# A change to a kernel

A Trainium2 kernel in raw Bass. Each change is traced through the code before it is run; then its result is given, and at the end why.

## The inputs

From the reference program:

~~~python
D_MODEL = 2048
BATCH = 1
SEQ = 256
DEPTH = 1
DEC_BATCH = 8
DEC_SEQ = 4
PAST_LEN = 1024
PAGE_SIZE = 128
HEAD_DIM = 128
A_GROUPS = ((128, 1), (512, 4), (2048, 16))
A_HPG = 2
A_HEADS = A_HPG * len(A_GROUPS)
A_QBLK = 128
B_HEADS = 4
B_BLOCK = 256
B_TOPK = 3
B_QBLK = 128
C_CHUNK = 128
C_GROUPS = 4
C_GROUP_DIM = 128
C_WIDTH = C_GROUPS * C_GROUP_DIM
D_WINDOWS = (2, 4, 8, 16)
D_GROUP_DIM = 128
D_WIDTH = len(D_WINDOWS) * D_GROUP_DIM
D_STATE = max(D_WINDOWS) - 1
D_FF = 5632
CONV_W = 3
REL_BUCKETS = 32
REL_MAX_EXACT = 16
REL_MAX_DIST = 2048
N_BIAS_HEADS = A_HEADS + B_HEADS
N_BRANCH = 4
EPS = 1e-6
NEG = -1e30
A_W = A_HEADS * HEAD_DIM
A_OUT = A_HPG * HEAD_DIM
B_W = B_HEADS * HEAD_DIM
OFF_AQ = 0
OFF_AK = OFF_AQ + A_W
OFF_AV = OFF_AK + A_W
OFF_BQ = OFF_AV + A_W
OFF_BK = OFF_BQ + B_W
OFF_BV = OFF_BK + B_W
OFF_C = OFF_BV + B_W
OFF_D = OFF_C + 2 * C_WIDTH
OFF_G = OFF_D + D_WIDTH
N_IN = OFF_G + N_BRANCH * D_MODEL
~~~

The reference program's inputs, by name, type and shape:

~~~text
x_prompt: float32 [1, 256, 2048]
x_sample: float32 [8, 4, 2048]
cache_win0: float32 [1, 8, 128, 2, 2, 128]
cache_win1: float32 [1, 8, 512, 2, 2, 128]
cache_win2: float32 [1, 8, 1024, 2, 2, 128]
cache_k: float32 [1, 80, 128, 4, 128]
cache_v: float32 [1, 80, 128, 4, 128]
page_table: int32 [8, 8]
state_pool: float32 [1, 8, 15, 512]
state_conv: float32 [1, 8, 2, 11264]
rel_bias_table: float32 [32, 10]
norm_mix_pre: float32 [1, 2048]
w_in: float32 [1, 2048, 13568]
c_ln_g: float32 [1, 512]
c_ws: float32 [1, 4, 128, 128]
c_bs: float32 [1, 4, 128]
d_w: float32 [1, 4, 128, 128]
d_scale: float32 [1, 512]
p_a: float32 [1, 256, 2048]
p_b: float32 [1, 512, 2048]
p_c: float32 [1, 512, 2048]
p_d: float32 [1, 512, 2048]
w_o: float32 [1, 2048, 2048]
norm_mix_post: float32 [1, 2048]
norm_ffn_pre: float32 [1, 2048]
w_up: float32 [1, 2048, 11264]
conv_w: float32 [1, 3, 11264]
conv_b: float32 [1, 11264]
w_down: float32 [1, 5632, 2048]
norm_ffn_post: float32 [1, 2048]
~~~

## The kernel

This version passes the check below. Parts that the changes do not touch are left out, as marked.

~~~python
from contextlib import ExitStack
import numpy as np
import concourse.bass as bass
from concourse import mybir
F32 = mybir.dt.float32
F32R = mybir.dt.float32r
I32 = mybir.dt.int32
ALU = mybir.AluOpType
ACT = mybir.ActivationFunctionType
AX = mybir.AxisListType
P = 128
D_MODEL, KC = 2048, 16
# ... lines 13 to 16 left out
A_HEADS, B_HEADS, HPG = 6, 4, 2
N_HEADS = A_HEADS + B_HEADS
# ... lines 19 to 35 left out
SEG = 4
UNIT_COLS = 512
N_RAW, N_SPLIT = 4, 2
N_UROW = 6
# ... lines 40 to 51 left out
        self.sem, self.known, self.key = sem, known, key
        self.n, self.round = 0, None
    def step(self, name, by=1):
        self.n += by
        self.known[self.key, name] = (self.n, self.round)
        return by
# ... lines 58 to 63 left out
    def at(self, name, i=None, back=0):
        n, loop = self.known.get((self.key, name), (1, None))
        if loop is None:
            return n
        per = self.known.get((self.key, "per", loop), 0)
        n -= back * per
        assert n >= 0, (self.key, name)
        return n if i is None else i * per + n
# ... lines 72 to 108 left out
def build(nc, known, d, o, ctx):
# ... lines 110 to 112 left out
    CH = TOK * 4
    R_XN = base
    R_Z = R_XN + 2 * KC * CH
    R_RAW = R_Z + 49152
    R_SPLIT = R_RAW + N_RAW * 8192
    R_M = R_SPLIT + 2 * N_SPLIT * 8192
    R_VTOK = R_M + N_O * CH
    R_U = R_VTOK + 2 * 1280 * 4 + 256
    R_SMALL = R_M + 2 * KC * CH
# ... lines 122 to 129 left out
        at = small[0]
        small[0] += (n + 31) // 32 * 32
        return sb(name, shape, dt, at)
    xn_hi = sb("xn_hi", [P, KC, TOK], F32R, R_XN)
    xn_lo = sb("xn_lo", [P, KC, TOK], F32R, R_XN + KC * CH)
    Z = sb("Z", [P, N_MIX, TOK], F32, R_Z)
    w_raw = [sb(f"w_raw{s}", [P, SEG, UNIT_COLS], F32, R_RAW + 8192 * s) for s in range(N_RAW)]
    w_hi = [sb(f"w_hi{s}", [P, SEG, UNIT_COLS], F32R, R_SPLIT + 8192 * s) for s in range(N_SPLIT)]
    w_lo = [sb(f"w_lo{s}", [P, SEG, UNIT_COLS], F32R, R_SPLIT + 8192 * (N_SPLIT + s)) for s in range(N_SPLIT)]
    x_nat = sb("x_nat", [P, 3, D_MODEL], F32, R_Z)
    xw = sb("xw", [P, KC, TOK], F32, R_Z + 3 * D_MODEL * 4)
    sq_n = sb("sq_n", [P, 2, 4, 512], F32, R_SPLIT + 8192 * N_SPLIT)
    sq_s = sb("sq_s", [NS, D_MODEL], F32, R_SPLIT + 8192)
    oh_prompt = sb("oh_prompt", [33, 4, 384], F32, R_Z + 3 * D_MODEL * 4 + KC * CH)
    x_T = sb("x_T", [P, KC, TOK], F32, R_M)
    prow = sb("prow", [88, 4, P], F32, R_M + KC * CH)
    nrow = sb("nrow", [72, P], F32, R_M + KC * CH + 2048)
    tabx = sb("tabx", [33, N_HEADS, P], F32, R_M + KC * CH + 2560)
    urow = sb("urow", [P, N_UROW, 384], F32, R_U)
    U = sb("U", [P, N_HEADS, 256], F32, R_U)
# ... lines 150 to 184 left out
    M_hi = sb("M_hi", [P, KC, TOK], F32R, R_M)
    M_lo = sb("M_lo", [P, KC, TOK], F32R, R_M + KC * CH)
    m_T = sb("m_T", [P, KC, TOK], F32, R_Z)
    x1 = sb("x1", [P, KC, TOK], F32, R_Z + KC * CH)
    hist_c = sb("hist_c", [P, 2 * FC, 16], F32, R_Z + 2 * KC * CH)
    crow = sb("crow", [P, 11, P], F32, R_Z + 2 * KC * CH + 2 * FC * 64)
# ... lines 191 to 203 left out
    gains = keep("gains", [P, 72])
# ... lines 205 to 207 left out
    tab = keep("tab", [33, N_HEADS])
    tab2 = keep("tab2", [65, N_HEADS])
# ... lines 210 to 234 left out
    NORM = {"mix_pre": 0, "mix_post": 16, "ffn_pre": 32, "ffn_post": 48, "c_ln": 64, "d_scale": 68}
    ps = nc.alloc_psum_tensor("ps", [P, 8, 512], F32)
    u_dram = nc.dram_tensor("u_dram", [N_HEADS, P, 384], F32)
    x_dram = nc.dram_tensor("x_dram", [P, KC, TOK], F32)
# ... lines 239 to 243 left out
    act = Count(sem("act_done"), known, "act")
    dve = Count(sem("dve_done"), known, "dve")
    pool = Count(sem("pool_done"), known, "pool")
    landed = {k: sem(f"landed_{k}") for k in
              ["prow", "nrow", "tab", "tab2", "oh_prompt", "x", "u", "x_saved", "hist", "ws", "dw", "small", "pages",
               "oh_sample", "x_back", "crow"]}
    x_landed = [sem(f"x_landed{q}") for q in range(4)]
    u_stored = [sem(f"u_stored{s}") for s in range(N_UROW)]
# ... lines 252 to 259 left out
    hi_ready, lo_ready, unit_done = sem("hi_ready"), sem("lo_ready"), sem("unit_done")
# ... lines 261 to 280 left out
    for h in range(B_HEADS):
        for m in range(2):
            units.append(([(Q_B + h, K_B + h, A_HEADS + h, A_HEADS + h)], 2 + h, m))
# ... lines 284 to 293 left out
    def unit_no(u0, per, i, j):
        if isinstance(i, int):
            return u0 + per * i + j, (u0 + per * i + j) // N_RAW, j % N_RAW, j % N_SPLIT
        return i * per + (u0 + j), i * (per // N_RAW) + (u0 + j) // N_RAW, j % N_RAW, j % N_SPLIT
    def ffn_unit(i, j):
        if isinstance(i, int) and i == 0:
            return unit_no(U_FFN, 12, 0, j)
        return unit_no(U_FFN - 4, 12, i, j)
    @block.sync
    def _(sp):
        sp.dma_start(x_nat[0:NS, 2, :], d["x_sample"].rearrange("n t c -> (n t) c")).then_inc(landed["x"], 16)
# ... lines 305 to 308 left out
        for name, dst, src in (
                ("nrow", nrow[0:16, :], d["norm_mix_pre"][0].rearrange("(c p) -> c p", p=P)),
                ("nrow", nrow[16:32, :], d["norm_mix_post"][0].rearrange("(c p) -> c p", p=P)),
                ("nrow", nrow[32:48, :], d["norm_ffn_pre"][0].rearrange("(c p) -> c p", p=P)),
                ("nrow", nrow[48:64, :], d["norm_ffn_post"][0].rearrange("(c p) -> c p", p=P)),
                ("nrow", nrow[64:68, :], d["c_ln_g"][0].rearrange("(c p) -> c p", p=P)),
                ("nrow", nrow[68:72, :], d["d_scale"][0].rearrange("(c p) -> c p", p=P)),
                ("tab", tab[0:32, :], d["rel_bias_table"])):
            sp.dma_start(dst, src).then_inc(landed[name], 16)
        def load(no, src):
            u, _, slot, _ = no
            if not isinstance(u, int) or u >= N_RAW:
                need = u - (N_RAW - 1)
                if not isinstance(need, int):
                    need = sp.snap(sp.to_reg(need))
                    sp.wait_ge(landed["x"], 16)
                sp.wait_ge(lo_ready, need)
            sp.dma_start(w_raw[slot][:, 0:src.shape[1], 0:src.shape[2]], src).then_inc(w_landed[slot], 16)
        def rows(w, r0, k, c0, n=UNIT_COLS):
            return w[bass.ds(r0, k * P), bass.ds(c0, n)].rearrange("(k p) c -> p k c", p=P)
        w_in, w_up, w_down = d["w_in"][0], d["w_up"][0], d["w_down"][0]
        def mix_group(i, h, g):
            for j in range(4):
                load(unit_no(4, 8, i, 4 * h + j), rows(w_in, j * 512, SEG, g * UNIT_COLS))
        for j in range(4):
            load(unit_no(0, 8, 0, j), rows(w_in, j * 512, SEG, 0))
        for name, dst, src in (
# ... lines 336 to 339 left out
                ("oh_prompt", oh_prompt[:, :, :], d["c_prompt"].rearrange("b (g i) -> b g i", g=4)),
# ... lines 341 to 346 left out
            sp.dma_start(dst, src).then_inc(landed[name], 16)
# ... lines 348 to 350 left out
        for s in range(N_UROW):
            sp.wait_ge(u_stored[s], 16 * len(range(s, N_HEADS, N_UROW)))
        sp.dma_start(U[:, :, :], bass.AP(u_dram.ap().tensor, P - 1, [[383, P], [P * 384, N_HEADS], [1, 256]]))\
            .then_inc(landed["u"], 16)
        for j in range(4):
            load(unit_no(36, 8, 0, j), rows(w_in, j * 512, SEG, 9 * UNIT_COLS))
        for j in range(4):
            load(unit_no(40, 8, 0, j), rows(w_in, j * 512, SEG, 10 * UNIT_COLS, 256))
# ... lines 359 to 361 left out
        for m in range(2):
            sp.wait_ge(act.sem, act.at(("k_tok", m)))
            sp.wait_ge(dve.sem, dve.at(("v_tok", m)))
            for g in range(3):
                if g == 0 and m == 0:
                    continue
# ... lines 368 to 393 left out
        for row, dst, n in ((0, 0, 32), (0, 32, 32), (32, 64, 1)):
            sp.dma_start(oh_sample[dst:dst + n, :], d["c_sample"][row:row + n, :]).then_inc(landed["oh_sample"], 16)
# ... lines 396 to 405 left out
        def value_loads(n, half):
            if half:
                sp.wait_ge(pe.sem, pe.at(("pv_b0", n)))
            elif n:
# ... lines 410 to 423 left out
        def gate_load(v):
            if v < N_GATE:
                i, b, j = v // 16, v // 4 % 4, v % 4
                load(unit_no(U_MIX, 16, 0, v), rows(w_in, j * 512, SEG, i * UNIT_COLS + (OFF_G + b * D_MODEL)))
            elif v < N_GATE + N_PROJ:
                i, b = (v - N_GATE) // 4, v % 4
                load(unit_no(U_MIX, 16, 0, v), rows(d["p_" + "abcd"[b]][0], 0, P_CHUNKS[b], i * UNIT_COLS))
# ... lines 431 to 434 left out
        sp.wait_ge(pe.sem, pe.at(("S", NA - 1)))
        sp.wait_ge(dve.sem, dve.at(("oc", 2)))
        sp.wait_ge(pool.sem, pool.at("z_own"))
        sp.wait_ge(landed["pages"], 16)
# ... lines 439 to 473 left out
        with sp.Fori(0, 2) as i:
            for g in range(2):
                for j in range(4):
                    load(unit_no(U_GATE, 8, i, 4 * g + j), rows(d["w_o"][0], j * 512, SEG, i * 1024 + g * UNIT_COLS))
        def up(i):
            for v in range(2):
                for j in range(4):
                    load(ffn_unit(i, 4 * v + j), rows(w_up, j * 512, SEG, i * UNIT_COLS + v * D_FF))
        def down(i):
            for j in range(4):
                load(ffn_unit(i, 8 + j if not (isinstance(i, int) and i == 11) else j),
                     rows(w_down, i * 512 - 512, SEG, j * UNIT_COLS))
# ... lines 486 to 510 left out
    def _(e):
# ... lines 512 to 553 left out
        e.wait_ge(landed["oh_sample"], 48)
# ... lines 555 to 576 left out
        e.dma_start(x1[:, :, :], x_dram.ap()).then_inc(landed["x_back"], 16)
        for c in range(8):
            rows_in = d["state_conv"][0].rearrange("n t c -> (n t) c")
            e.dma_start(crow[16 * c:16 * c + 16, :, :],
                        bass.AP(rows_in.tensor, rows_in.offset + c * P, [[2 * D_FF, 16], [8 * P, 11], [1, P]]))\
                .then_inc(landed["crow"], 16)
        e.wait_ge(landed["x_back"], 16)
# ... lines 584 to 608 left out
    def _(e):
        def hi(no, k=SEG, n=UNIT_COLS):
            u, r, slot, s = no
            e.wait_ge(w_landed[slot], r * 16 + 16)
            if not isinstance(u, int) or u >= N_SPLIT:
                e.wait_ge(unit_done, u - 1)
            e.activation(w_hi[s][:, 0:k, 0:n], w_raw[slot][:, 0:k, 0:n], ACT.Copy).then_inc(hi_ready, 1)
        def squares(tag, src, sq, q, ready):
            for s, v in ready:
                e.wait_ge(s, v)
            e.activation(sq[:, q], src[:, 4 * q:4 * q + 4, :], ACT.Square).then_inc(act.sem, act.step((tag, "sq", q)))
        def norm_hi(c, n):
            e.wait_ge(dve.sem, dve.at(("mix_pre", "w", c + n - 1)))
            e.activation(xn_hi[:, c:c + n, :], xw[:, c:c + n, :], ACT.Copy).then_inc(act.sem, act.step(("mix_pre", "hi", c)))
        e.wait_ge(pool.sem, pool.at("col1"))
        e.activation(col[0:1, 15:16], ones[0:1, 0:1], ACT.Sqrt).then_inc(act.sem, act.step("first_root"))
# ... lines 625 to 644 stand in the diff
        for c, n in FIRST[3:5]:
            norm_hi(c, n)
        def bias_rows(h0, h1):
            for h in range(h0, h1):
# ... lines 649 to 655 stand in the diff
                e.dma_start(u_dram.ap()[h], urow[:, h % N_UROW, :]).then_inc(u_stored[h % N_UROW], 16)
        def z_out(g, side, n, done):
            e.wait_ge(unit_done, done)
            e.activation(Z[:, bass.ds(g * 4, n), :], ps[:, 4 * side:4 * side + n, 0:TOK], ACT.Copy).then_inc(z_copied, 1)
# ... lines 660 to 677 stand in the diff
        e.wait_ge(unit_done, U_MIX)
        e.dma_start(ws_nat[:, :, :], d["c_ws"][0].rearrange("g t s -> t g s")).then_inc(landed["ws"], 16)
        e.wait_ge(lo_ready, U_MIX)
        e.dma_start(dw[:, :, :], d["d_w"][0].rearrange("g c e -> c g e")).then_inc(landed["dw"], 16)
        e.dma_start(hist_rows[:, :], d["state_pool"][0].rearrange("n j c -> (n j) c")).then_inc(landed["hist"], 16)
        e.wait_ge(z_copied, 11)
        e.activation(Z[:, U_C:X_D, :], Z[:, U_C:X_D, :], ACT.Gelu_apprx_tanh).then_inc(act.sem, act.step("gelu"))
        for m in range(3):
            n = P if m < 2 else NS
            e.wait_ge(pe.sem, pe.at(("tok", 2 * m)))
            e.activation(k_tok[0:n, m, :], view(ps, n, 0, [[1, 1280]]), ACT.Copy)\
                .then_inc(act.sem, act.step(("k_tok", m)))
        e.wait_ge(dve.sem, dve.at("xc"))
# ... lines 691 to 694 left out
        e.activation(ws_T[:, :, :], view(ps, P, 6 * 512, [[P, 4], [1, P]]), ACT.Copy)\
            .then_inc(act.sem, act.step("ws_T"))
        e.wait_ge(pe.sem, pe.at("xdT"))
        e.activation(xd_rows[0:HIST, 0, :], ps[0:HIST, 7, :], ACT.Copy).then_inc(act.sem, act.step("xd_prompt"))
        e.activation(xd_rows[:, 1, :], ps[0:NS, 3, :], ACT.Copy).then_inc(act.sem, act.step("xd_own"))
        e.wait_ge(landed["x_saved"], 16)
        def scaled_d(c):
            e.wait_ge(pe.sem, pe.at(("dy", c)))
            e.activation(O[:, 10 + c, :], ps[:, 5 - c % 2, 0:TOK], ACT.Identity,
                         scale=gains[:, NORM["d_scale"] + c:NORM["d_scale"] + c + 1])\
                .then_inc(act.sem, act.step(("od", c)))
        def prompt_out(k):
            groups, oc, m = units[k]
            e.wait_ge(pe.sem, pe.at(("PV", k)))
            e.activation(O[:, oc, m * P:m * P + P], ps[:, value_bank(k), 384:512], ACT.Copy)\
# ... lines 710 to 713 left out
            e.wait_ge(dve.sem, dve.at(("nm", k)))
            e.activation(view(Lp, P, lp, [[1, n]]), view(Lp, P, lp, [[1, n]]), ACT.Exp, bias=col[:, c:c + 1],
                         accum_out=col[:, 3 + c:4 + c]).then_inc(act.sem, act.step(("E", k)))
        exponentials(0)
        for k, (groups, oc, m) in enumerate(units):
            _, lp, _, at = room(k)
            n = len(groups) * (m + 1) * P
            if k:
                prompt_out(k - 1)
            if k >= NA - 1 and k + 1 < NU:
                exponentials(k + 1)
            e.wait_ge(pe.sem, pe.at(("PT", k)))
            e.activation(view(PTp, P, lp, [[1, n]]), view(ps, P, at, [[1, n]]), ACT.Copy)\
# ... lines 727 to 735 stand in the diff
        def gate_hi(v):
            if v < N_GATE + N_PROJ:
                hi(unit_no(U_MIX, 16, 0, v), k=SEG if v < N_GATE else P_CHUNKS[v % 4])
            elif v < N_GATE + N_PROJ + 2:
                hi(unit_no(U_GATE, 8, 0, v - N_GATE - N_PROJ))
        def sigmoid(g):
            e.wait_ge(unit_done, U_MIX + 4 * g + 4)
            if g:
                e.wait_ge(sig_saved, 16 * g)
            e.activation(sig[:, :, :], ps[:, 4:8, 0:TOK], ACT.Sigmoid).then_inc(sig_ready, 1)
        def even_keys(n, q):
            e.wait_ge(keys_turned, 8 * n + q + 1)
            e.activation(kt_b[:, q % 4, :], ps[:, 0, :], ACT.Copy).then_inc(keys_even, 1)
        def probs_b(n):
            e.wait_ge(pe.sem, pe.at(("ptb", n)))
            e.activation(pt_b[:, 0:8, :, 0:NT], view(ps, P, 2 * 512, [[16, 8], [NT, B_HEADS], [1, NT]]), ACT.Copy)\
                .then_inc(act.sem, act.step(("pt_b0", n)))
            e.activation(pt_b[0:NS, 8, :, 0:NT], view(ps, NS, 2 * 512 + P, [[NT, B_HEADS], [1, NT]]), ACT.Copy)\
# ... lines 754 to 772 left out
        def near_keys(n):
            e.wait_ge(pe.sem, pe.at(("kTa", 0, n)))
            e.activation(kt_1[:, 0, :], ps[:, 0, :], ACT.Copy).then_inc(act.sem, act.step(("kt_a", 0, n)))
        def far_keys(n):
            e.wait_ge(pe.sem, pe.at(("kTa", 2, n)))
            e.activation(kt_2[:, :, :, :], view(ps, P, 0, [[256, HPG], [P, 2], [1, P]]), ACT.Copy)\
                .then_inc(act.sem, act.step(("kt_a", 2, n)))
        gate_hi(0)
        for k in range(2):
            e.wait_ge(pe.sem, pe.at(("bias_b", k)))
            e.activation(bias_b[:, 512 * k:512 * k + 512], ps[:, 4 + k, :], ACT.Copy)\
# ... lines 784 to 786 left out
        for v in range(N_GATE):
# ... lines 788 to 791 left out
            if v == N_GATE - 2:
                e.wait_ge(dve.sem, dve.at(("o", NB - 1)))
                for h in range(2):
                    e.activation(O_hi[:, 7 * h:7 * h + 7, :], O[:, 7 * h:7 * h + 7, :], ACT.Copy)\
# ... lines 796 to 821 left out
        for p in range(N_PROJ):
            gate_hi(N_GATE + p + 2)
            if p % 4 == 3:
                e.wait_ge(merged_f, p // 4 + 1)
                e.activation(M_hi[:, p - 3:p + 1, :], acc[:, :, :], ACT.Copy).then_inc(merged_hi, 1)
# ... lines 827 to 833 left out
        def high_chunks(c0, c1):
            for c in range(c0, c1):
                g = NORM["ffn_pre"] + c
                e.wait_ge(dve.sem, dve.at(("x1", max(a for a, _ in CHUNKS if a <= c))))
                e.activation(xn_hi[:, c, :], x1[:, c, :], ACT.Identity, scale=gains[:, g:g + 1])\
                    .then_inc(act.sem, act.step(("ffn_pre", "hi", c)))
# ... lines 840 to 845 left out
        for n in range(2, 17):
            hi(unit_no(U_GATE, 8, 0, n))
            if n % 4 == 1:
                g = n // 4 - 1
                out_squares(g)
                for c in range(4):
                    k = NORM["mix_post"] + 4 * g + c
                    e.activation(m_T[:, 4 * g + c, :], ps[:, 4 * (g % 2) + c, 0:TOK], ACT.Identity,
                                 scale=gains[:, k:k + 1]).then_inc(m_copied, 1)
        out_squares(3)
        hi(ffn_unit(0, 1))
        col_root("mix_post")
        e.wait_ge(pe.sem, pe.at("histc"))
        e.activation(view(hist_c, P, 0, [[1, 1408]]), view(ps, P, 0, [[1, 1408]]), ACT.Copy)\
            .then_inc(act.sem, act.step("hist_c"))
        high_chunks(0, 8)
        hi(ffn_unit(0, 2))
        high_chunks(8, 12)
        hi(ffn_unit(0, 3))
        high_chunks(12, 16)
        def act_high(i):
            e.wait_ge(act_f, i)
            e.activation(act_hi[:, :, 0:NP_TOK], hc[0][:, :, 0:NP_TOK], ACT.Copy).then_inc(act_hi_ready, 1)
            e.activation(view(act_hi, P, NP_TOK, [[TOK, 4], [NT, NB], [1, NT]]),
                         view(hc[0], P, HS, [[HW, 4], [NT + 2, NB], [1, NT]]), ACT.Copy).then_inc(act_hi_ready, 1)
# ... lines 871 to 881 left out
        def ffn_round(i):
            down = not isinstance(i, int) or i > 0
            early = isinstance(i, int) and i < 2
            if not early:
                hi(ffn_unit(i, 0))
                hi(ffn_unit(i, 1))
            window_copy(i, 0)
            if early and down:
                hi(ffn_unit(i, 2))
            if down:
                act_high(i)
            for j in range((3 if down else 4) if early else 2, 6):
                hi(ffn_unit(i, j))
# ... lines 895 to 899 left out
            hi(ffn_unit(i, 6))
            if not down:
                col_root("ffn_pre")
            hi(ffn_unit(i, 7))
            if not down:
                e.wait_ge(pe.sem, pe.at(("ffn_pre", "rstd")))
                e.activation(view(stat, P, 2 * TOK, [[144, 2], [1, 144]]), view(ps, P, 288, [[512, 2], [1, 144]]), ACT.Copy)\
                    .then_inc(act.sem, act.step(("ffn_pre", "rstd")))
            window_copy(i, 3)
            for j in (8, 9):
                hi(ffn_unit(i, j) if down else ffn_unit(1, j - 8))
# ... lines 911 to 913 left out
            if down:
                hi(ffn_unit(i, 10))
                window_copy(i, 6)
                hi(ffn_unit(i, 11))
# ... lines 918 to 921 left out
        hi(ffn_unit(11, 0))
        e.wait_ge(unit_done, ffn_unit(11, 0)[0])
        act_high(11)
        hi(ffn_unit(11, 1))
        hi(ffn_unit(11, 2))
        hi(ffn_unit(11, 3))
# ... lines 928 to 932 left out
        e.activation(tail_rows[:, 0:12, :], view(ps, 7 * TAIL, 0, [[P, 12], [1, P]]), ACT.Copy)\
            .then_inc(act.sem, act.step("tail_rows0"))
        e.activation(tail_rows[0:4 * TAIL, 12, :], ps[0:4 * TAIL, 3, 0:P], ACT.Copy)\
            .then_inc(act.sem, act.step("tail_rows"))
        col_root("ffn_post")
        for m in range(3):
# ... lines 939 to 941 left out
            e.activation(y_nat[0:n, m, 0:1024], view(ps, n, b * 512, [[1, 1024]]), ACT.Copy)\
                .then_inc(act.sem, act.step(("y", m)))
    @block.vector
    def _(e):
        def lo(no, k=SEG, n=UNIT_COLS):
            u, _, slot, s = no
            e.wait_ge(hi_ready, u + 1)
            e.tensor_tensor(w_lo[s][:, 0:k, 0:n], w_raw[slot][:, 0:k, 0:n], w_hi[s][:, 0:k, 0:n].bitcast(F32),
                            ALU.subtract).then_inc(lo_ready, 1)
        def scaled(c, n):
            for k in range(c, c + n):
                e.scalar_tensor_tensor(out=xw[:, k, :], in0=x_T[:, k, :], scalar=gains[:, k:k + 1],
                                       in1=ps[:, 7, 0:TOK], op0=ALU.mult, op1=ALU.mult)\
                    .then_inc(dve.sem, dve.step(("mix_pre", "w", k)))
        def norm_lo(c, n):
# ... lines 957 to 967 stand in the diff
        e.wait_ge(dve.sem, dve.at("x_ss"))
        e.tensor_scalar(col[:, 9:11], col[:, 12:14], 1.0 / D_MODEL, EPS, ALU.mult, ALU.add)\
# ... lines 970 to 975 stand in the diff
        e.tensor_tensor(view(stat, P, TOK, [[P, 2], [1, P]]), view(ident, P, 0, [[0, 2], [1, P]]),
# ... lines 977 to 990 stand in the diff
        norm_lo(2, 2)
        scaled(4, 4)
        lo(unit_no(0, 8, 0, 1))
        norm_lo(4, 4)
        e.wait_ge(landed["tab"], 16)
        e.wait_ge(pool.sem, pool.at("tab_neg"))
        e.tensor_copy(tabx[:, :, :], view(tab, 33, 0, [[1, N_HEADS], [0, P]])).then_inc(dve.sem, dve.step("tabx"))
        scaled(8, 4)
        norm_lo(8, 4)
        e.wait_ge(pe.sem, pe.at("prowT"))
        e.tensor_copy(conv[:, :, :], view(ps, P, 5 * 512, [[88, 4], [1, 88]])).then_inc(dve.sem, dve.step("conv"))
        scaled(12, 4)
        lo(unit_no(0, 8, 0, 2))
        norm_lo(12, 4)
        lo(unit_no(0, 8, 0, 3))
        e.wait_ge(landed["tab2"], 32)
        e.wait_ge(pool.sem, pool.at("tab_a0"))
        for rows in (slice(0, 32), slice(64, 65)):
            e.tensor_copy(tab_a[rows, :, 0:HPG], tab2[rows, 0:A_HEADS].rearrange("b (g h) -> b g h", h=HPG))\
                .then_inc(dve.sem, dve.step("tab_a"))
        e.wait_ge(pool.sem, pool.at("tab_b0"))
        e.tensor_copy(view(tab_b, 65, 0, [[32, B_HEADS], [P + 1, NT]]), view(tab2, 65, A_HEADS, [[1, B_HEADS], [0, NT]]))\
# ... lines 1013 to 1018 left out
        with e.Fori(0, 4) as i:
            for j in range(8):
                lo(unit_no(4, 8, i, j))
        for j in range(4):
            lo(unit_no(36, 8, 0, j))
        for j in range(4):
            lo(unit_no(40, 8, 0, j), n=256)
# ... lines 1026 to 1029 left out
        e.wait_ge(landed["x_saved"], 16)
# ... lines 1031 to 1043 left out
        def c_norm():
            e.wait_ge(act.sem, act.at("c_sd"))
            e.reciprocal(stat[:, 2, :], stat[:, 1, :]).then_inc(dve.sem, dve.step("c_rstd"))
            e.wait_ge(dve.sem, dve.at("c_rstd"))
            for c in range(4):
                g = NORM["c_ln"] + c
                e.scalar_tensor_tensor(out=vn[:, c, :], in0=vn[:, c, :], scalar=gains[:, g:g + 1], in1=stat[:, 2, :],
                                       op0=ALU.mult, op1=ALU.mult).then_inc(dve.sem, dve.step(("vn", c)))
# ... lines 1052 to 1069 left out
        def d_pooled():
            e.wait_ge(pool.sem, pool.at("s16"))
            sums = [xe_b, xe_a, xe_b, xe_a]
            for c in range(4):
                e.tensor_tensor(sums[c][:, c, HIST:HIST + 15], sums[c][:, c, HIST:HIST + 15],
                                ramp[:, 16 * c:16 * c + 15], ALU.mult).then_inc(dve.sem, dve.step(("ramp", c)))
            e.wait_ge(dve.sem, dve.at(("ramp", 3)))
            for c in range(4):
                e.scalar_tensor_tensor(out=pooled[:, c, 0:NP_TOK], in0=sums[c][:, c, HIST:XS], scalar=1.0 / D_WIN[c],
                                       in1=Z[:, X_D + c, 0:NP_TOK], op0=ALU.mult, op1=ALU.subtract)\
                    .then_inc(dve.sem, dve.step(("pooled0", c)))
                e.scalar_tensor_tensor(out=view(pooled, P, c * TOK + NP_TOK, [[NT, NB], [1, NT]]),
                                       in0=view(sums[c], P, c * XE + XS + HIST, [[HIST + NT, NB], [1, NT]]),
                                       scalar=1.0 / D_WIN[c],
                                       in1=view(Z, P, (X_D + c) * TOK + NP_TOK, [[NT, NB], [1, NT]]),
# ... lines 1085 to 1099 stand in the diff
            groups, oc, m = units[k]
            bank, lp, c, _ = room(k)
            ng, nk, h0 = len(groups), (m + 1) * P, groups[0][3]
            n = ng * nk
            e.wait_ge(pe.sem, pe.at(("S", k)))
            if k >= 2:
                e.wait_ge(pe.sem, pe.at(("PT", k - 2 if k < NA else max(NA - 2, k - 3))))
            e.scalar_tensor_tensor(out=view(Lp, P, lp, [[nk, ng], [1, nk]]),
                                   in0=view(ps, P, 512 * bank, [[256, ng], [1, nk]]), scalar=SCALE,
                                   in1=view(U, P, h0 * 256 + 256 - nk, [[512, ng], [1, nk]]),
                                   op0=ALU.mult, op1=ALU.add).then_inc(dve.sem, dve.step(("L", k)))
            e.wait_ge(dve.sem, dve.at(("L", k)))
            e.tensor_reduce(col[:, c:c + 1], view(Lp, P, lp, [[1, n]]), AX.X, ALU.max, negate=True)\
                .then_inc(dve.sem, dve.step(("nm", k)))
        def normalise(k):
            groups, oc, m = units[k]
            _, lp, c, _ = room(k)
            n = len(groups) * (m + 1) * P
            e.wait_ge(act.sem, act.at(("E", k)))
            e.reciprocal(col[:, 6 + c:7 + c], col[:, 3 + c:4 + c]).then_inc(dve.sem, dve.step(("rs", k)))
            e.wait_ge(dve.sem, dve.at(("rs", k)))
            e.tensor_scalar(view(Lp, P, lp, [[1, n]]), view(Lp, P, lp, [[1, n]]), col[:, 6 + c:7 + c], None, ALU.mult)\
# ... lines 1122 to 1128 stand in the diff
                logits(j)
            beside(k)
        def gate_lo(v):
            if v < N_GATE + N_PROJ:
                lo(unit_no(U_MIX, 16, 0, v), k=SEG if v < N_GATE else P_CHUNKS[v % 4])
            elif v < N_GATE + N_PROJ + 2:
                lo(unit_no(U_GATE, 8, 0, v - N_GATE - N_PROJ))
        e.wait_ge(pe.sem, pe.at("bias_own"))
        for g in range(3):
            e.tensor_copy(view(bias_a, P, 320 + 32 * g, [[96, NB], [1, NS]]),
                          view(ps, P, (6 * 512, 6 * 512 + 256, 7 * 512)[g], [[NS, NB], [1, NS]]))\
                .then_inc(dve.sem, dve.step(("bias_own", g)))
        e.tensor_copy(bias_b[:, PAST:PAST + NB * NS], ps[:, 7, 256:512]).then_inc(dve.sem, dve.step("bias_own_b"))
        gate_lo(0)
# ... lines 1143 to 1297 left out
        def low_chunks(c0, c1):
            for c in range(c0, c1):
                g = NORM["ffn_pre"] + c
                e.wait_ge(act.sem, act.at(("ffn_pre", "hi", c)))
                e.scalar_tensor_tensor(out=xn_lo[:, c, :], in0=x1[:, c, :], scalar=gains[:, g:g + 1],
                                       in1=xn_hi[:, c, :].bitcast(F32), op0=ALU.mult, op1=ALU.subtract)\
                    .then_inc(dve.sem, dve.step(("ffn_pre", "lo", c)))
        for j in range(2, 17):
            lo(unit_no(U_GATE, 8, 0, j))
# ... lines 1307 to 1313 left out
        for c in range(4):
            k = NORM["mix_post"] + 12 + c
            e.tensor_scalar(m_T[:, 12 + c, :], ps[:, 4 + c, 0:TOK], gains[:, k:k + 1], None, ALU.mult)\
                .then_inc(m_copied, 1)
        lo(ffn_unit(0, 1))
# ... lines 1319 to 1321 left out
        e.wait_ge(landed["x_back"], 16)
# ... lines 1323 to 1330 left out
        lo(ffn_unit(0, 2))
# ... lines 1332 to 1334 left out
        lo(ffn_unit(0, 3))
# ... lines 1336 to 1382 left out
        def ffn_round(i):
            fixed = isinstance(i, int)
            down, before = not fixed or i > 0, not fixed or i > 1
            if before:
                y_add(i - 1, 2, ffn_unit(i - 1, 10))
                lo(ffn_unit(i, 0))
                y_add(i - 1, 3, ffn_unit(i - 1, 11))
                lo(ffn_unit(i, 1))
            if fixed and down:
                lo(ffn_unit(i, 2))
            if down:
                product(i)
            if not fixed:
                lo(ffn_unit(i, 2))
# ... lines 1397 to 1399 left out
            for j in range(3 if down else 4, 7):
                lo(ffn_unit(i, j))
# ... lines 1402 to 1407 left out
            if not down:
                col_variance("ffn_pre", 2, 288)
                col_rstd("ffn_pre")
                lo(ffn_unit(i, 7))
            h_out(i, 0, u0 + 4)
            conv_pair(i, 0, 0)
            if down:
                lo(ffn_unit(i, 7))
            conv_pair(i, 0, 2)
            if not down:
                lo(ffn_unit(1, 0))
                lo(ffn_unit(1, 1))
            if down:
                lo(ffn_unit(i, 8))
                lo(ffn_unit(i, 9))
            h_out(i, 1, u0 + 8)
            if down:
                y_add(i, 0, ffn_unit(i, 8))
                lo(ffn_unit(i, 10))
            conv_pair(i, 1, 0)
            if down:
                y_add(i, 1, ffn_unit(i, 9))
                lo(ffn_unit(i, 11))
# ... lines 1431 to 1435 left out
        lo(ffn_unit(11, 0))
# ... lines 1437 to 1440 left out
        lo(ffn_unit(11, 1))
        y_add(11, 0, ffn_unit(11, 0))
        lo(ffn_unit(11, 2))
        y_add(11, 1, ffn_unit(11, 1))
        lo(ffn_unit(11, 3))
# ... lines 1446 to 1455 left out
        for q in range(4):
            for c in range(4 * q, 4 * q + 4):
                g = NORM["ffn_post"] + c
                e.scalar_tensor_tensor(out=m_T[:, c, :], in0=m_T[:, c, :], scalar=gains[:, g:g + 1],
# ... lines 1460 to 1472 left out
    def _(e):
        def turn(dst, src, n):
            return e.transpose(dst, src, ident[0:n, 0:n])
# ... lines 1476 to 1481 left out
        def unit(no, x_hi, x_lo, k0, side, first, last, k=SEG, n=4, fresh=None):
            u, _, _, s = no
            e.wait_ge(lo_ready, u + 1)
            for r in range(k):
                if fresh == "ffn_pre" or fresh and any(a == k0 + r for a, _ in FIRST):
                    e.wait_ge(dve.sem, dve.at((fresh, "lo", k0 + r)))
                for c in range(n):
                    dst = ps[:, 4 * side + c, 0:TOK]
                    cols = slice(c * P, c * P + P)
                    e.matmul(dst, w_hi[s][:, r, cols], x_hi[:, k0 + r, :], start=first and r == 0, stop=False)
                    e.matmul(dst, w_hi[s][:, r, cols], x_lo[:, k0 + r, :], start=False, stop=False)
                    mm = e.matmul(dst, w_lo[s][:, r, cols], x_hi[:, k0 + r, :], start=False,
                                  stop=last and r == k - 1)
            mm.then_inc(unit_done, 1)
        def keep_busy(bank, n):
# ... lines 1497 to 1508 stand in the diff
                e.wait_ge(k.sem, k.at(("x_T", c - 4)))
            for m in range(3):
                n = P if m < 2 else NS
                mm = turn(ps[:, c % 4, m * P:m * P + n], x_nat[0:n, m, c * P:c * P + P], n)
# ... lines 1513 to 1529 stand in the diff
        for j in range(4):
            unit(unit_no(0, 8, 0, j), xn_hi, xn_lo, 4 * j, 0, j == 0, j == 3, fresh="mix_pre")
            if j == 0:
                e.wait_ge(landed["prow"], 32)
                for r in range(4):
                    mm = turn(ps[:, 5, 88 * r:88 * r + 88], prow[:, r, :], 88)
                mm.then_inc(pe.sem, pe.step("prowT"))
                e.wait_ge(landed["oh_prompt"], 16)
# ... lines 1538 to 1546 stand in the diff
                e.wait_ge(z_copied, i * 2 + h)
                group([unit_no(4, 8, i, 4 * h + j) for j in range(4)], 1 - h)
        e.wait_ge(z_copied, 8)
        group([unit_no(36, 8, 0, j) for j in range(4)], 1)
        e.wait_ge(z_copied, 9)
        group([unit_no(40, 8, 0, j) for j in range(4)], 0, n=2)
        e.wait_ge(z_copied, 11)
        e.wait_ge(act.sem, act.at("gelu"))
        for k in range(4):
            mm = e.matmul(ps[:, 6, 0:TOK], ones[:, :], Z[:, V_C + k, :], start=k == 0, stop=k == 3)
        mm.then_inc(pe.sem, pe.step("vsum"))
        for r in range(6):
            m, v = r // 2, r % 2
            n = P if m < 2 else NS
# ... lines 1561 to 1564 left out
            for c, chunk in enumerate(chunks):
                mm = turn(view(ps, n, 1536 * v + P * c, [[1, P]]), Z[:, chunk, m * P:m * P + n], P)
# ... lines 1567 to 1571 left out
        e.wait_ge(landed["ws"], 16)
        for g in range(4):
            mm = turn(ps[:, 6, g * P:g * P + P], ws_nat[:, g, :], P)
# ... lines 1575 to 1577 left out
        for c in range(4):
            turn(ps[0:HIST, 7, c * P:c * P + P], Z[:, X_D + c, NP_TOK - HIST:NP_TOK], P)
            mm = turn(ps[0:NS, 3, c * P:c * P + P], Z[:, X_D + c, NP_TOK:TOK], P)
        mm.then_inc(pe.sem, pe.step("xdT"))
        e.wait_ge(landed["hist"], 16)
        e.wait_ge(act.sem, act.at("ws_T"))
        for c in range(4):
            mm = turn(ps[:, 6, 120 * c:120 * c + 120], hist_rows[:, c * P:c * P + P], 120)
        mm.then_inc(pe.sem, pe.step("histT"))
        def c_turned(m):
# ... lines 1588 to 1591 left out
            for c in range(4):
                mm = turn(ps[0:n, 4 + m % 2, c * P:c * P + P], vn[:, c, m * P:m * P + n], P)
            mm.then_inc(pe.sem, pe.step(("vnT", m)))
        def c_spread():
            e.wait_ge(landed["small"], 16 * 5)
# ... lines 1597 to 1607 left out
            bank = 4 + m % 2
            e.matmul(ps[:, bank, 0:4 * n], ones[0:1, :], bias, start=True, stop=False, skip_group_check=True)
            for g in range(4):
                w = ws_T[:, g, :] if m < 2 else view(wd, NS, g * NS, [[1, NS]])
                mm = e.matmul(ps[:, bank, g * n:g * n + n], vc_tok[0:n, m, g * P:g * P + P], w,
                              start=False, stop=g == 3, skip_group_check=True)
            mm.then_inc(pe.sem, pe.step(("mix", m)))
        def d_product(c):
            if c == 0:
                e.wait_ge(landed["dw"], 16)
                e.wait_ge(dve.sem, dve.at(("oc", 2)))
            e.wait_ge(dve.sem, dve.at(("pooled", c)))
            if c >= 2:
                e.wait_ge(act.sem, act.at(("od", c - 2)))
# ... lines 1622 to 1641 stand in the diff
                e.wait_ge(act.sem, act.at("xd_own"))
            if k >= 2:
                e.wait_ge(act.sem, act.at(("O", k - 2 if k < NA else max(NA - 2, k - 4))))
            for g, (qc, kc, _, _) in enumerate(groups):
                mm = e.matmul(view(ps, P, 512 * room(k)[0] + 256 * g, [[1, (m + 1) * P]]), Z[:, qc, m * P:m * P + P],
                              Z[:, kc, 0:(m + 1) * P], start=True, stop=True)
            mm.then_inc(pe.sem, pe.step(("S", k)))
        e.wait_ge(act.sem, act.at(("k_tok", 2)))
        logits(0)
        for k, (groups, oc, m) in enumerate(units):
            bank, lp, _, at = room(k)
            for j in range(ahead(k - 1) + 1 if k else 1, ahead(k) + 1):
                logits(j)
            blocks = [(g, b) for g in range(len(groups)) for b in range(m + 1)]
# ... lines 1656 to 1667 stand in the diff
                mm = e.matmul(ps[:, value_bank(k), 384:512], v_tok[:, b, v * P:v * P + P],
                              view(PTp, P, lp + n * P, [[1, P]]), start=n == 0, stop=n == len(blocks) - 1)
            mm.then_inc(pe.sem, pe.step(("PV", k)))
        e.wait_ge(pool.sem, pool.at("oh_r"))
        e.wait_ge(dve.sem, dve.at("tabr"))
        e.wait_ge(act.sem, act.at(("O", NU - 1)))
        def biased_a(g, off, n, step, bank, at):
            for t in range(NT):
                mm = e.matmul(ps[32 * t:32 * t + 32, bank, at:at + n], tab_a[:, g, :],
                              oh_sample[:, off + step * t:off + step * t + n], start=True, stop=True)
            return mm
        def biased_b(dst, off, n, step):
            for t in range(NT):
                mm = e.matmul(dst, tabr_b[:, t, :], oh_r[:, off + step * t:off + step * t + n],
# ... lines 1682 to 1692 left out
        for h in range(HPG):
            mm = turn(ps[0:96, 3, h * P:h * P + P], view(z_own, P, (V_A + 3 * h) * NS, [[1, 96]]), P)
# ... lines 1695 to 1697 left out
        def turn_keys(n, q):
# ... lines 1699 to 1703 left out
            elif n:
                k = dve if q % 2 else act
                e.wait_ge(k.sem, k.at(("kt_a", q + 2, n - 1)))
            for r in range(4):
                mm = turn(ps[:, q % 2, r * P:r * P + P], k_half[:, r, h * P:h * P + P], P)
# ... lines 1709 to 1786 left out
        def near_keys(n):
            e.wait_ge(win_landed[1], 64 * n + 64)
            for h in range(HPG):
                e.wait_ge(keys_odd if h else keys_even, 4 * n + 4)
                for r in range(4):
                    mm = turn(ps[:, h, r * P:r * P + P], w1[:, r, h * P:h * P + P], P)
# ... lines 1793 to 1802 left out
        def far_keys(n):
            e.wait_ge(win_landed[2], 64 * n + 64)
            e.wait_ge(act.sem, act.at(("kt_a", 0, n)))
            for h in range(HPG):
                for b in range(2):
                    mm = turn(ps[:, 0, (2 * h + b) * P:(2 * h + b) * P + P], w2[:, b, h * P:h * P + P], P)
# ... lines 1809 to 1811 left out
            for h in range(HPG):
                mm = turn(ps[:, 1, h * P:h * P + P], w0[:, h * P:h * P + P], P)
# ... lines 1814 to 1824 left out
        for v in range(N_GATE):
# ... lines 1826 to 1829 left out
            unit(unit_no(U_MIX, 16, 0, v), xn_hi, xn_lo, 4 * (v % 4), 1, v % 4 == 0, v % 4 == 3)
# ... lines 1831 to 1871 left out
        for p in range(N_PROJ):
# ... lines 1873 to 1877 left out
            unit(unit_no(U_MIX, 16, 0, N_GATE + p), O_hi, O_lo, O_CHUNK[b], p % 2, True, True, k=P_CHUNKS[b])
        with e.Fori(0, 2) as i:
            for g in range(2):
                e.wait_ge(m_copied, i * (4 + 4 * g))
                e.wait_ge(p_used, 15 + g)
                for j in range(4):
                    if g == 0 and j % 3 == 0:
                        e.wait_ge(merged_lo, 4 if j else 3)
                    unit(unit_no(U_GATE, 8, i, 4 * g + j), M_hi, M_lo, 4 * j, g, j == 0, j == 3)
        e.wait_ge(m_copied, 12)
        e.wait_ge(landed["crow"], 16 * 8)
        for k in range(11):
            mm = turn(view(ps, P, k * P, [[1, P]]), crow[:, k, :], P)
# ... lines 1891 to 1896 left out
        keep_busy(6, 8)
# ... lines 1898 to 1900 left out
        keep_busy(6, 8)
# ... lines 1902 to 1937 left out
        for k in range(13):
            n = 7 * TAIL if k < 12 else 4 * TAIL
            mm = turn(view(ps, n, k * P, [[1, P]]), view(tails, P, k * 7 * TAIL, [[1, n]]), P)
# ... lines 1941 to 1946 left out
        keep_busy(5, 6)
# ... lines 1948 to 1950 left out
        keep_busy(5, 16)
        e.wait_ge(act.sem, act.at("tail_rows"))
        for m in range(3):
            n = P if m < 2 else NS
            b = 4 * (m % 2)
            if m == 1:
                e.wait_ge(dve.sem, dve.at(("ffn_post", "w", KC - 1)))
# ... lines 1958 to 1960 left out
            for c in range(KC):
# ... lines 1962 to 1964 left out
                mm = turn(view(ps, n, b * 512 + c * P, [[1, P]]), m_T[:, c, m * P:m * P + n], P)
# ... lines 1966 to 1989 left out
~~~

## The check

Each version is built for the chip and then run in the instruction-level simulator with its race detector on. The run must end, and the outputs must be finite and agree with the reference within bounds. A version can fail by a data race, a semaphore race, a deadlock, NaN or inf, wrong values, a read of memory that it has not written, or a refusal by the build. The simulator fills memory that was never written with NaN and refuses most reads of bytes that still belong to an earlier tile. The race detector takes semaphore waits and drains, with what follows from them, as order. Queue order serves between TensorE's matmuls and transposes, except in the row-tile case below; on another engine it does not order a compute instruction's write after an earlier compute instruction's read, whatever the distance. It also counts as data races, when nothing orders them, two engines on one PSUM bank and 32-partition quadrant, reads included; two matmuls from different row tiles of one tiling mode into one bank and quadrant; and two Pool instructions in which different Q7 cores both read or both write the same 16 partitions, the cores being counted from each operand's start partition. A wait on an engine's compute instruction covers its earlier compute instructions. Most reads of SBUF or PSUM bytes last written under another tensor's name are refused, padding included.

## Change 1, to the kernel above

~~~diff
--- before.py
+++ after.py
@@ -625,20 +625,28 @@
         e.wait_ge(landed["x"], 16)
         e.activation(sq_s[:, :], x_nat[0:NS, 2, :], ACT.Square, accum_out=col[0:NS, 8:9])\
             .then_inc(act.sem, act.step(("x_sq", 2)))
-        for q in range(4):
+        def row_squares(q):
             e.wait_ge(x_landed[q], 16)
             for m in range(2):
                 e.activation(sq_n[:, m, q, :], x_nat[:, m, 512 * q:512 * q + 512], ACT.Square,
                              accum_out=col[:, 4 * m + q:4 * m + q + 1]).then_inc(act.sem, act.step(("x_sq", m)))
-            c = 4 * q + 3
+        def turned(c):
             e.wait_ge(pe.sem, pe.at(("xT", c)))
             e.activation(x_T[:, c, :], ps[:, 3, 0:TOK], ACT.Copy).then_inc(act.sem, act.step(("x_T", c)))
+        row_squares(0)
+        turned(3)
+        row_squares(1)
+        row_squares(2)
+        turned(7)
+        hi(unit_no(0, 8, 0, 0))
+        row_squares(3)
+        turned(11)
         e.wait_ge(dve.sem, dve.at("x_var"))
         e.activation(col[:, 12:15], col[:, 9:12], ACT.Sqrt).then_inc(act.sem, act.step("x_sd"))
+        turned(15)
         e.wait_ge(dve.sem, dve.at(("x_T", KC - 2)))
         e.wait_ge(act.sem, act.at(("x_T", KC - 1)))
         e.dma_start(x_dram.ap(), x_T[:, :, :]).then_inc(landed["x_saved"], 16)
-        hi(unit_no(0, 8, 0, 0))
         for c, n in FIRST[0:3]:
             norm_hi(c, n)
         hi(unit_no(0, 8, 0, 1))
@@ -649,7 +657,7 @@
                 e.wait_ge(pe.sem, pe.at(("urow", h)))
                 if h >= N_UROW:
                     e.wait_ge(u_stored[h % N_UROW], 16 * (h // N_UROW))
-                e.activation(urow[:, h % N_UROW, :], ps[:, 4 + h % 3, 0:384], ACT.Copy)\
+                e.activation(urow[:, h % N_UROW, :], ps[:, 4 + h % 4, 0:384], ACT.Copy)\
                     .then_inc(act.sem, act.step(("urow", h)))
             for h in range(h0, h1):
                 e.wait_ge(act.sem, act.at(("urow", h)))
@@ -660,18 +668,19 @@
         hi(unit_no(0, 8, 0, 2))
         norm_hi(*FIRST[5])
         hi(unit_no(0, 8, 0, 3))
-        bias_rows(0, 5)
-        bias_rows(5, 7)
-        bias_rows(7, N_HEADS)
+        bias_rows(0, 3)
+        bias_rows(3, 6)
+        hi(unit_no(4, 8, 0, 0))
+        bias_rows(6, N_HEADS)
         with e.Fori(0, 4) as i:
-            for h in range(2):
-                for j in range(4):
-                    hi(unit_no(4, 8, i, 4 * h + j))
-                    if j == 1:
-                        z_out(i * 2 + h, h, 4, i * 8 + (4 + 4 * h))
+            for j in range(1, 9):
+                hi(unit_no(4, 8, i, j))
+                if j % 4 == 1:
+                    z_out(i * 2 + j // 4, j // 4, 4, i * 8 + (4 + 4 * (j // 4)))
         for g in range(2):
             for j in range(4):
-                hi(unit_no(36 + 4 * g, 8, 0, j), n=256 if g else UNIT_COLS)
+                if g or j:
+                    hi(unit_no(36 + 4 * g, 8, 0, j), n=256 if g else UNIT_COLS)
                 if j == 1:
                     z_out(8 + g, g, 4, 36 + 4 * g)
         z_out(10, 0, 2, U_MIX)
@@ -727,9 +736,9 @@
                 .then_inc(act.sem, act.step(("pt", k)))
             if k < NA - 1:
                 exponentials(k + 1)
-            if k in (5, 6):
-                scaled_d(2 * k - 10)
-                scaled_d(2 * k - 9)
+            if k in (6, 7):
+                scaled_d(2 * k - 12)
+                scaled_d(2 * k - 11)
         prompt_out(NU - 1)
         e.wait_ge(dve.sem, dve.at(("P", NU - 1)))
         e.wait_ge(stored, n_stored[1])
@@ -957,11 +966,13 @@
             e.wait_ge(act.sem, act.at(("mix_pre", "hi", c)))
             e.tensor_tensor(xn_lo[:, c:c + n, :], xw[:, c:c + n, :], xn_hi[:, c:c + n, :].bitcast(F32), ALU.subtract)\
                 .then_inc(dve.sem, dve.step(("mix_pre", "lo", c)))
-        for c in range(KC):
-            if c % 4 == 3:
-                continue
+        def turned(c):
             e.wait_ge(pe.sem, pe.at(("xT", c)))
             e.tensor_copy(x_T[:, c, :], ps[:, c % 4, 0:TOK]).then_inc(dve.sem, dve.step(("x_T", c)))
+        for c in (0, 1, 2, 4, 5, 6, 8, 9, 10):
+            turned(c)
+        lo(unit_no(0, 8, 0, 0))
+        turned(12)
         e.wait_ge(act.sem, act.at(("x_sq", 1)))
         e.tensor_reduce(col[:, 12:14], view(col, P, 0, [[4, 2], [1, 4]]), AX.X, ALU.add)\
             .then_inc(dve.sem, dve.step("x_ss"))
@@ -970,6 +981,10 @@
             .then_inc(dve.sem, dve.step("x_var0"))
         e.tensor_scalar(col[:, 11:12], col[:, 8:9], 1.0 / D_MODEL, EPS, ALU.mult, ALU.add)\
             .then_inc(dve.sem, dve.step("x_var"))
+        e.wait_ge(pe.sem, pe.at("nrowT"))
+        e.tensor_copy(gains[:, :], ps[:, 6, 0:72]).then_inc(dve.sem, dve.step("gains"))
+        turned(13)
+        turned(14)
         e.wait_ge(act.sem, act.at("x_sd"))
         e.reciprocal(col[:, 6:9], col[:, 12:15]).then_inc(dve.sem, dve.step("x_rs"))
         e.wait_ge(dve.sem, dve.at("x_rs"))
@@ -977,14 +992,11 @@
                         view(col, P, 6, [[1, 2], [0, P]]), ALU.mult).then_inc(dve.sem, dve.step("x_diag0"))
         e.tensor_scalar(stat[:, 1, NP_TOK:TOK], ident[:, 0:NS], col[:, 8:9], None, ALU.mult)\
             .then_inc(dve.sem, dve.step("x_diag"))
-        e.wait_ge(pe.sem, pe.at("nrowT"))
-        e.tensor_copy(gains[:, :], ps[:, 6, 0:72]).then_inc(dve.sem, dve.step("gains"))
         e.wait_ge(dve.sem, dve.at("gains"))
         e.wait_ge(act.sem, act.at(("x_T", KC - 1)))
         e.wait_ge(pe.sem, pe.at("x_rstd"))
         scaled(0, 1)
         scaled(1, 1)
-        lo(unit_no(0, 8, 0, 0))
         norm_lo(0, 1)
         norm_lo(1, 1)
         scaled(2, 2)
@@ -1085,15 +1097,17 @@
                                        op0=ALU.mult, op1=ALU.subtract).then_inc(dve.sem, dve.step(("pooled", c)))
         def beside(k):
             if k == 0:
+                c_norm()
+            if k == 1:
                 c_tokens(0)
                 c_tokens(1)
-            if k == 1:
+            if k == 2:
                 c_tokens(2)
                 c_own()
-            if k == 2:
+            if k == 3:
                 c_gated(0)
                 c_gated(1)
-            if k == 3:
+            if k == 4:
                 c_gated(2)
                 d_pooled()
         def logits(k):
@@ -1122,7 +1136,6 @@
                 .then_inc(dve.sem, dve.step(("P", k)))
         e.wait_ge(landed["u"], 16)
         logits(0)
-        c_norm()
         for k in range(NU):
             normalise(k)
             for j in range(ahead(k - 1) + 1 if k else 1, ahead(k) + 1):
@@ -1497,12 +1510,12 @@
             for _ in range(n):
                 e.matmul(ps[:, bank, 0:P], ones[:, :], ident[:, :], start=True, stop=True)
         e.wait_ge(pool.sem, pool.at("ident"))
-        keep_busy(6, 8)
         e.wait_ge(landed["x"], 16)
         for c in range(KC):
             if c % 4 == 0:
-                if c:
-                    keep_busy(6, 2)
+                if c == 12:
+                    e.wait_ge(landed["nrow"], 16 * 6)
+                    turn(ps[:, 6, 0:72], nrow[:, :], 72).then_inc(pe.sem, pe.step("nrowT"))
                 e.wait_ge(x_landed[c // 4], 16)
             if c >= 4:
                 k = act if c % 4 == 3 else dve
@@ -1513,17 +1526,16 @@
             mm.then_inc(pe.sem, pe.step(("xT", c)))
         def bias_rows(h0, h1):
             for h in range(h0, h1):
-                if h >= 3:
-                    e.wait_ge(act.sem, act.at(("urow", h - 3)))
-                e.matmul(ps[:, 4 + h % 3, 0:384], tabx[:, h, :], oh_prompt[:, h // 2 if h < A_HEADS else 3, :],
+                if h >= 4:
+                    e.wait_ge(act.sem, act.at(("urow", h - 4)))
+                elif h == 3:
+                    e.wait_ge(dve.sem, dve.at(("mix_pre", "w", KC - 1)))
+                e.matmul(ps[:, 4 + h % 4, 0:384], tabx[:, h, :], oh_prompt[:, h // 2 if h < A_HEADS else 3, :],
                          start=True, stop=True).then_inc(pe.sem, pe.step(("urow", h)))
-        e.wait_ge(landed["nrow"], 16 * 6)
-        turn(ps[:, 6, 0:72], nrow[:, :], 72).then_inc(pe.sem, pe.step("nrowT"))
-        keep_busy(5, 4)
         e.wait_ge(dve.sem, dve.at("x_diag"))
         e.matmul(ps[:, 7, 0:TOK], ones[:, :], stat[:, 1, :], start=True, stop=True)\
             .then_inc(pe.sem, pe.step("x_rstd"))
-        keep_busy(5, 10)
+        keep_busy(5, 4)
         def group(nos, side, n=4):
             for j, no in enumerate(nos):
                 unit(no, xn_hi, xn_lo, 4 * j, side, j == 0, j == 3, n=n)
@@ -1538,9 +1550,11 @@
             elif j == 1:
                 e.wait_ge(dve.sem, dve.at("tabx"))
                 e.wait_ge(dve.sem, dve.at("conv"))
-                bias_rows(0, 5)
+                bias_rows(0, 3)
             elif j == 2:
-                bias_rows(5, N_HEADS)
+                bias_rows(3, 6)
+            else:
+                bias_rows(6, N_HEADS)
         e.wait_ge(act.sem, act.at(("urow", N_HEADS - 1)))
         with e.Fori(0, 4) as i:
             for h in range(2):
@@ -1622,20 +1636,20 @@
             e.matmul(ps[:, 5 - c % 2, 0:TOK], dw[:, c, :], pooled[:, c, :], start=True, stop=True)\
                 .then_inc(pe.sem, pe.step(("dy", c)))
         def beside(k):
-            if k == 0:
+            if k == 1:
                 c_turned(0)
                 c_turned(1)
-            if k == 1:
+            if k == 2:
                 c_turned(2)
                 c_spread()
-            if k == 2:
+            if k == 3:
                 c_mixed(0)
                 c_mixed(1)
-            if k == 3:
+            if k == 4:
                 c_mixed(2)
-            if k in (5, 6):
-                d_product(2 * k - 10)
-                d_product(2 * k - 9)
+            if k in (6, 7):
+                d_product(2 * k - 12)
+                d_product(2 * k - 11)
         def logits(k):
             groups, oc, m = units[k]
             if k == 1:
@@ -1656,12 +1670,18 @@
             beside(k)
             if k == 0:
                 e.wait_ge(dve.sem, dve.at("xe_hist"))
+            if k == 8:
+                e.wait_ge(act.sem, act.at(("od", 3)))
+            if k >= 8:
+                keep_busy(4, 2)
             e.wait_ge(dve.sem, dve.at(("P", k)))
             if k:
                 e.wait_ge(act.sem, act.at(("pt", k - 1 if k < NA else max(NA - 1, k - 2))))
             for n, _ in enumerate(blocks):
                 mm = turn(view(ps, P, at + n * P, [[1, P]]), view(Lp, P, lp + n * P, [[1, P]]), P)
             mm.then_inc(pe.sem, pe.step(("PT", k)))
+            if k >= 8:
+                keep_busy(4, 2)
             e.wait_ge(act.sem, act.at(("pt", k)))
             for n, (g, b) in enumerate(blocks):
                 v = groups[g][2]
~~~

### Trace

1. The hunks in order.
   - ScalarE prologue: row squares and x_T copies become `row_squares` and `turned`. `hi(unit_no(0, 8, 0, 0))` moves in front of `row_squares(3)`. Touches sq_n, x_T, col, w_hi[0], bank 3.
   - ScalarE and TensorE bias rows: four banks 4 to 7 instead of three, split 3/3/4.
   - ScalarE: `hi` of unit 4 is pulled ahead, and the Fori runs j from 1 to 8. Unit 36 is dropped from the tail.
   - ScalarE and TensorE: scaled_d and d_product move to k 6, 7.
   - VectorE prologue: `lo(unit_no(0, 8, 0, 0))` moves before the wait on `("x_sq", 1)`. The gains copy and the turns of 13 and 14 move too.
   - VectorE and TensorE `beside` shift by one unit; c_norm moves into `beside(0)`.
   - TensorE: nrowT moves to c == 12 (bank 6), and keep_busy calls are dropped, shortened or added (bank 4 for k >= 8).

2. The prologue overlays in bytes, relative to R_SPLIT, with N_SPLIT = 2.
   - w_hi[0] is 0 to 8192 and w_hi[1] is 8192 to 16384.
   - w_lo[0] is at 8192 * (2 + 0) = 16384 to 24576, and w_lo[1] is 24576 to 32768.
   - `sq_s` at R_SPLIT + 8192 covers 8192 to 16384, which is w_hi[1].
   - `sq_n = sb("sq_n", [P, 2, 4, 512], F32, R_SPLIT + 8192 * N_SPLIT)` starts at 16384 and is 2 * 4 * 2048 = 16384 bytes long. Its m = 0 half is therefore w_lo[0] and its m = 1 half is w_lo[1].

3. Does the early `hi` of unit 0 collide with the squares? It writes w_hi[0], bytes 0 to 8192, which neither sq_s nor sq_n touches. It reads w_raw[0] after w_landed[0] reaches 16. u = 0 is below N_SPLIT, so there is no unit_done wait. The ScalarE side closes.

4. Does the early `lo` of unit 0 collide with the squares? It writes `w_lo[s][:, 0:k, 0:n]` with s = 0, k = 4, n = 512, so bytes 16384 to 24576 on all 128 partitions.
   - Its own wait is `e.wait_ge(hi_ready, u + 1)`, that is hi_ready >= 1.
   - On ScalarE, row_squares(0), (1) and (2) come before that hi. A wait on an engine's compute instruction covers its earlier compute instructions, so the m = 0 writes for q = 0, 1, 2 are ordered before `lo`.
   - row_squares(3) is issued after the hi, so hi_ready = 1 says nothing about it. Its m = 0 instruction writes `sq_n[:, 0, 3, :]`, offset 3 * 2048 = 6144, bytes 22528 to 24576. Those are exactly w_lo[0][:, 3, :].

5. Does some other wait order the pair? Candidates from the VectorE side: before `lo`, VectorE has waited only on `("xT", c)` up to c = 10.
   - On TensorE, xT 10 follows xT 8 and 9, with waits on x_T 4 to 6 from VectorE and on x_T 3 from ScalarE (at c = 7). ScalarE's x_T 3 and x_T 7 both precede row_squares(3) on its queue, so none of these implies that row_squares(3) has ended.
   - The wait that would cover it, `e.wait_ge(act.sem, act.at(("x_sq", 1)))`, now stands after `lo` and `turned(12)`.
   - From the ScalarE side: row_squares(3) waits only on x_landed[3], a DMA landing. Nothing printed there waits on lo_ready or dve.sem. The instructions just before it are the hi (waiting on w_landed) and turned(7) (waiting on xT 7).
   - So neither direction is ordered. Before the change `lo` came after the x_sq wait, which covered all the squares.

6. What the two engines do in time: hi_ready going to 1 releases `lo` on VectorE, while row_squares(3) is next on ScalarE's queue. Two engines write the same 2 KiB per partition without order. A late square would also leave w_lo[0] segment 3 holding squares under another name when TensorE reads it, but the unordered writes come first.

7. Remaining prologue. Is there a cycle? xT 12 waits on VectorE x_T 8, turned(12) stands after `lo`, and `lo` needs hi, which needs turned(7). xT 7 needs x_T 3, done first. x_T 11 on ScalarE waits on xT 11, which needs x_T 7. x_var needs x_sq 1 from row_squares(3). turned(15) needs xT 15, which waits on x_T 11. It runs forward. nrowT in bank 6 is written before `gains` reads it, and the wait on 16 * 6 moved with it.

8. Bias rows: bank 7 is first used at h = 3, which waits on `("mix_pre", "w", KC - 1)`, VectorE's last read of the rstd in bank 7. h >= 4 waits on urow h - 4, the same bank's previous reader. Bank 5 for h = 1 is guarded by `conv`. ScalarE reads `4 + h % 4`, which matches.

9. Unit numbers in the Fori: j = 8 gives u = i * 8 + 12 and slot 8 % 4 = 0, with r = i * 2 + 3. For i = 0 this is unit 12, and for i = 3 unit 36, which the tail skips through `if g or j`. z_out at j = 1 and 5 gives indices 2i and 2i + 1 with done = 8i + 4 and 8i + 8, as before. The pulled-ahead unit 4 waits on unit_done >= 3, and TensorE's unit 2 comes after bias_rows(0, 3), which ScalarE has already served. This closes.

10. Late changes: d_product and scaled_d shift alike, and c_norm precedes c_tokens. keep_busy(4, 2) at k >= 8 waits on od 3, ScalarE's last printed read of bank 4 by scaled_d; bank 5 is not touched. The `room` banks are in left-out lines and decide nothing here.

11. Forecast: the write of sq_n[:, 0, 3, :] by ScalarE and the write of w_lo[0][:, 3, :] by VectorE share bytes 22528 to 24576 and have no order on any schedule. The race detector should report this early in the prologue, ahead of any stale read or wrong product that could follow.

Verdict before the run: it fails with a data race (chance of passing: 3 in 100).

### Result

The version failed with a data race.

~~~text
RaceCondition: Single-core race (core 0)
WRITE(w_lo0_58) without proper synchronization with prior op WRITE(sq_n_62) which is Activation instruction #12, but this WRITE is only synchronized with Activation instructions through #11.
Prior Instruction I-3065 : ACT Activation wait:S[x_landed3]>=16 out=[dt.float32@sq_n_62_set+1536:[[4096, 128], [1, 512]], dt.float32@col_146_set+3:[[16, 128], [1, 1]]] in=[dt.float32@x_nat_60_set+1536:[[6144, 128], [1, 512]], 0, 1, 0] func=ActivationFunctionType.Square  update:S[act_done]++1
Current Instruction I-4310 : DVE TensorTensor wait:S[hi_ready]>=1 out=[dt.float32r@w_lo0_58_set:[[2048, 128], [1, 2048]]] in=[dt.float32@w_raw0_52_set:[[2048, 128], [1, 2048]], dt.float32@w_hi0_56_set:[[2048, 128], [1, 2048]]] op=AluOpType.subtract  update:S[lo_ready]++1
~~~

## Trying a fix

Steps 4 and 5 found it. Prior #12, counting `first_root` as #1, is the `m = 0` square of `row_squares(3)`, at `sq_n` offset 1536; #11 is the moved `hi`. Its `hi_ready` 1 releases `lo` over `w_lo0`. Only the `("x_sq", 1)` wait, now placed too late, covers #12.

~~~diff
--- before.py
+++ after.py
@@ -972,7 +972,7 @@
         for c in (0, 1, 2, 4, 5, 6, 8, 9, 10):
             turned(c)
+        e.wait_ge(act.sem, act.at(("x_sq", 1)))
         lo(unit_no(0, 8, 0, 0))
         turned(12)
-        e.wait_ge(act.sem, act.at(("x_sq", 1)))
         e.tensor_reduce(col[:, 12:14], view(col, P, 0, [[4, 2], [1, 4]]), AX.X, ALU.add)\
             .then_inc(dve.sem, dve.step("x_ss"))
~~~

The moved wait orders every square before `lo` writes `w_lo[0]`, and the early `hi` stays. No cycle forms: the last squares need only `x_landed[3]`, the `hi` and `turned(7)`, none of which waits on `lo` or on `turned(12)`. No count changes. The remaining risk is a second fault hidden by this early one, most likely in the shifted `beside` work or in `keep_busy(4, 2)`, whose neighbouring banks rest on left-out lines. Chance of passing: 85 in 100.

The patched version passed the check.

The pass confirms that the moved wait orders the squares before `lo`. It is a cure, though the patched version was not run on a chip. "Only the `("x_sq", 1)` wait" is false: `e.wait_ge(act.sem, act.at("x_sd"))` covers #12 too, later still. The patch gives up the overlap of `lo` and `turned(12)` with `row_squares(3)`. Moving `lo` down past the old wait would also do. The shifted `beside` work was not tested alone.

## Why change 1 failed

The rule comes from the check: a wait on a compute instruction covers that engine's earlier compute instructions, not later ones. Before the change, `lo` came after the waits on `("x_sq", 1)` and `"x_sd"` on VectorE's queue. A chip is exposed too: the Trainium skill's architecture page calls unsynced concurrent access to the same memory a real hazard, and a late square would overwrite low weights that TensorE reads. Not run on a chip.

The trace in hindsight. Step 4 decided it, with the byte sums of step 2 and the search for other waits in step 5. The result settles that no other wait ordered the pair. The cycle check of step 7, the bank 7 order of step 8 and the unit numbers of step 9 agree with the patched version, which keeps those lines. Step 10 left the `room` banks, in left-out lines, open; the pass in the simulator shows no conflict there. No second fault showed.

To carry over. When a producer is moved ahead of other work on its queue, and its consumer ahead of a wait, check whether the consumer's buffer overlays scratch that the overtaken instructions still write: the semaphore of a compute producer covers the producer itself and its engine's earlier compute instructions, not what is issued after it.
